# A change to a kernel

A Trainium2 kernel in raw Bass. Each change is traced through the code before it is run; then its result is given, and at the end why.

## The inputs

From the reference program:

~~~python
D_MODEL = 1024
BATCH = 1
SEQ = 512
DEPTH = 1
N_MIXERS = 2
N_META = 16
FOX_HEADS = 16
FOX_HEAD_DIM = D_MODEL // FOX_HEADS
FOX_Q_BLOCK = 128
HGRN_EXPAND = 128
HGRN_HEADS = D_MODEL // HGRN_EXPAND
HGRN_DK = HGRN_EXPAND
HGRN_DV = D_MODEL // HGRN_HEADS
HGRN_CHUNK = 64
FFN_HIDDEN = -(-8 * D_MODEL // (3 * 256)) * 256
N_FOX = (DEPTH + N_MIXERS - 1) // N_MIXERS
N_HGRN = DEPTH // N_MIXERS
EPS = 1e-6
CHUNK = 64
D_CONV = D_MODEL
CONV_K = 31
SSM_EXPAND = 2
D_INNER = SSM_EXPAND * D_MODEL
SSM_HEADDIM = 64
SSM_HEADS = D_INNER // SSM_HEADDIM
SSM_GROUPS = 4
SSM_HPG = SSM_HEADS // SSM_GROUPS
SSM_STATE = 128
SSM_CONV_K = 4
N_BRANCHES = 2
IN_GLU = 2 * D_CONV
IN_Z = D_INNER
IN_XBC = D_INNER + 2 * SSM_GROUPS * SSM_STATE
IN_DT = SSM_HEADS
IN_GATE = N_BRANCHES * D_MODEL
D_IN_PROJ = IN_GLU + IN_Z + IN_XBC + IN_DT + IN_GATE
MOE_GROUPS = 8
MOE_EXPERTS_PER_GROUP = 8
N_EXPERTS = MOE_GROUPS * MOE_EXPERTS_PER_GROUP
MOE_TOP_K = 2
D_FF_EXPERT = D_MODEL // 2
def setup_inputs(seed=0):
    out = dict(first_inputs(seed))
    for name, value in second_inputs(seed + 1).items():
        if name != "x":
            out[name + "_2"] = value
    return out
def setup_inputs(seed=0):
    import zlib
    import numpy as np
    out = dict(_drawn_inputs(seed))
    spreads = {}
    factors = {'attn_norm': 6.557,
     'ffn_norm': 3.544,
     'fox_q_norm': 8.0,
     'fox_k_norm': 8.0,
     'b_ada_2': 2.958,
     'norm1_g_2': 7.913,
     'cv_dw_b_2': 8.0,
     'cv_ln_g_2': 8.0,
     'cv_ln_b_2': 8.0,
     'ssm_conv_b_2': 8.0,
     'd_skip_2': 168.803,
     'ssm_norm_g_2': 8.0,
     'norm2_g_2': 6.317,
     'b_grp_2': 8.0,
     'b_er_2': 8.0,
     'final_g_2': 23.86}
    for name, (base, spread) in spreads.items():
        noise = np.random.default_rng([zlib.crc32(name.encode()), seed]).standard_normal(out[name].shape)
        drawn = base * np.exp(spread * noise) if base else spread * noise
        out[name] = jnp.asarray(drawn.astype(out[name].dtype))
    for name, factor in factors.items():
        out[name] = (out[name] * factor).astype(out[name].dtype)
    return out
~~~

## The kernel

This version passes the check below. Parts that the changes do not touch are left out, as marked.

~~~python
from collections import namedtuple
from contextlib import ExitStack
import numpy as np
import concourse.bass as bass
from concourse import mybir
F32 = mybir.dt.float32
U32 = mybir.dt.uint32
I32 = mybir.dt.int32
F32R = mybir.dt.float32r
ALU = mybir.AluOpType
ACT = mybir.ActivationFunctionType
AX = mybir.AxisListType.X
T = 512
NM = 16
L = T + NM
# ... lines 16 to 23 left out
CONST_COLS = [("ident", 128), ("ones", 128), ("bones", 128), ("ustrict", 128), ("cmask", 128), ("smask", 128),
              ("iota8", 8), ("iota64", 64), ("tok", 4), ("eps", 1), ("sel4", 1), ("sel16", 16), ("half", 1), ("val", 8), ("one_eps", 2), ("eps2", 1), ("zero", 8)]
PARAM_COLS = [("attn_norm", 8), ("ffn_norm", 8), ("final_norm", 8), ("qg", 1), ("kg", 1), ("bf", 1), ("norm1", 8),
# ... lines 27 to 36 left out
PO, PN = offsets(PARAM_COLS)
# ... lines 38 to 41 left out
DMA_SEMS = ["const", "in0", "in1", "in2", "in3", "param", "ol", "c_d", "nck0", "nck1", "w0", "w1", "w2", "w3", "m0", "m1", "m2", "m3", "m4",
            "spill", "sgs0", "sgs1", "yspill", "ysp0", "ysp1", "y01", "ymix", "sgb", "x2b", "rw", "n2d0", "n2d1", "scat",
            "xg0", "xg1", "yo0", "yo1", "g2", "g2b", "acs_d", "ab0", "ab1", "ab2", "out"]
SEMS = ["sq", "sq_used", "dg", "lo_p", "lo_d", "hn", "hnm", "hn_hi", "sc", "gr_hi", "gr_lo", "gr_used",
        "nsq", "nrm", "lp_d", "lp_a", "cscan", "nckm", "qk", "sdone", "pmax", "pexp", "prec", "pnorm", "pv", "o_hi", "o_lo",
        "fn", "fn_hi", "hid_hi", "hid_lo", "x2", "n1", "n1_hi", "uzero", "cv", "xbc", "bc", "alog", "acs",
        "tk_d", "tk2", "cvc", "cvn", "cv_s", "cv_hi", "xs", "cb", "mrel", "mexp", "mm", "xd", "yg", "yl",
        "y_hi", "mx", "x2r", "m_hi", "m_lo", "n2s", "n2", "rt_d", "rt_a", "wk", "ohs", "kp", "ovi", "slot", "list", "asn",
        "xt", "sl", "ht", "fc_a", "fc_d", "res", "dve_c"]
LOOP_SEMS = ["load", "gather", "xt", "xtc", "h", "hc", "ht", "silu", "mul", "y", "yc", "store", "next", "end", "pad"]
Use = namedtuple("Use", "bank n full free ap")
# ... lines 53 to 55 left out
class Banks:
    def __init__(self, ps, full, free):
        self.ps, self.full, self.free = ps, full, free
        self.turn, self.count, self.uses = 0, [0] * 8, {}
    def take(self, *key, bank=None, skip=()):
        if bank is None:
            while self.turn % 8 in skip:
                self.turn += 1
            bank = self.turn % 8
            self.turn += 1
        assert key not in self.uses, key
        self.uses[key] = Use(bank, self.count[bank], self.full[bank], self.free[bank], self.ps[:, bank, :])
        self.count[bank] += 1
# ... lines 69 to 73 left out
    def wait_ge(self, sem, value):
        if self.seen.get(id(sem), 0) < value:
            self.seen[id(sem)] = value
            self.engine.wait_ge(sem, value)
class Count:
    def __init__(self, sem):
        self.sem, self.n = sem, 0
    def next(self):
        self.n += 1
        return self.sem
def norm_at(stage, j):
    if stage == "k":
        return (j - 5 if j > 4 else None), (j - 4 if j >= 4 else None)
    if stage == "v":
        return (3 + j if j < 5 else None), (4 + j if j < 4 else None)
    if stage == "q":
        return (6 + j if j >= 2 else None), (7 + j if j >= 1 else None)
    return 14 + j, (15 if j == 0 else None)
def conv_tiles(q):
    out = [(what, nt) for nt in (2 * q, 2 * q + 1) for what in ("ua", "ub")]
    return out + [(what, nt) for what in ("xbc", "cg") for nt in (2 * q, 2 * q + 1)]
def state_tiles():
    out = [("xbc", 8 + j) for j in range(4)]
    for g in range(4):
        z = [("z", 4 * g + i) for i in range(4)]
        x = [("xbc", 12 + 4 * g + j) for j in range(4)] if g < 3 else [("eg", nt) for nt in range(NG, 8)]
        out += z[0:3] + x[0:2] + z[3:4] + x[2:4]
# ... lines 101 to 109 stand in the diff
            for seg in range(2 if done < 8 else 1):
                t("nm", done, seg, skip=skip)
    t("x")
    t("xq")
    t("xb")
    t("xm")
    for c in range(2):
        if c:
            t("km", c)
        for nt in range(4 * c, 4 * c + 4):
            t("k", nt)
            norm("k", nt)
            if nt == 1:
                t("km", 0)
        t("ks", c)
        ada(c)
    t("f", 0)
    t("f", 1)
    for c in range(2):
        t("vm", c)
        for tt in range(4):
            t("v", c, tt)
        held = {ps("v", c, tt).bank for tt in range(4)}
        for kk in range(4):
            norm("v", 4 * c + kk, held)
        t("vs", c)
        ada(2 + c)
    for nt in range(8):
        t("q", nt)
        norm("q", nt)
        if nt % 4 == 3:
            ada(4 + nt // 4)
    for nt in range(8):
        t("g", nt)
        if nt < 2:
            norm("g", nt)
        if nt == 1:
            ada(6)
    ps.before = list(ps.count)
    for m in range(32 + 3):
        if 2 <= m < 34:
            t("t", m - 2, bank=4)
            t("tm", m - 2, bank=7)
        if m >= 3 and (m - 3) % 4 == 0:
            t("o", (m - 3) // 4, bank=6)
# ... lines 155 to 163 stand in the diff
            t("hg", nt)
            t("hu", nt)
            if nt in (1, 3, 5):
# ... lines 167 to 173 stand in the diff
    taps = {6, 7}
    for q in range(4):
        for what, nt in conv_tiles(q):
            t(what, nt, skip=taps)
        if q == 0:
            t("dt", skip=taps)
        if q == 1:
            t("dtt", skip=taps)
    t("red", skip=taps)
    held = taps | {ps("red").bank}
    for tt in range(4):
        t("bt", tt, skip=held)
    t("eg", 0, skip=held)
    t("acc", skip=held)
    t("eg", 1, skip=held)
    t("sb", skip=held)
    t("eg", 2, skip=held)
    t("sc", skip=held)
    t("eg", 3)
    t("ln")
    t("lnb")
    t("eg", 4)
    t("eg", 5)
    for nt in range(8):
        t("co", nt)
    for j in range(4):
# ... lines 200 to 206 left out
            t("xt", g, c)
        for c in range(3):
            t("st", g, c)
        t("z", p + 2)
        t("yo", p)
        t("yd", p)
        t(*(("xbc", n) if g < 3 else ("eg", NG)))
        if g > 0:
            t("gn", g - 1)
        t("yo", p + 1)
        t("yd", p + 1)
        if g > 0:
            t("gnb", g - 1)
        t(*(("xbc", n + 1) if g < 3 else ("eg", NG + 1)))
        t("z", p + 3)
        t("yo", p + 2)
        t("yd", p + 2)
        if g < 3:
            t("xbc", n + 2)
            t("xbc", n + 3)
        t("yo", p + 3)
        t("yd", p + 3)
    t("gn", 3)
    t("gnb", 3)
    t("rx")
    for nt in range(8):
# ... lines 233 to 239 stand in the diff
    for tt in range(4):
        for half in range(2):
            t("tok", tt, half, "n2")
    for tt in range(4):
        if tt == 2:
            t("pos")
        for half in range(2):
            t("tok", tt, half, "h2", skip={ps("pos").bank} if tt > 1 else ())
    t("list")
    t("ov")
    def gather(q):
        t("mx", q, 0)
        t("mx", q, 1)
    gather(0)
    for n in range(NE + 2):
        if n < NE:
            if n % 2 == 0 and n + 2 < NE:
                gather(n // 2 + 1)
            t("mh", n)
        if 1 <= n <= NE:
            t("mt", n - 1)
        if n >= 2:
            t("my", n - 2)
def weight_table(a, RG, RR, wf, wdt, sem):
    loads, grans, filled = [], [], [0, 0]
    def load(*parts):
# ... lines 266 to 268 left out
        for off, (nk, n), src in parts:
# ... lines 270 to 279 left out
    def rows(w, c0):
# ... lines 281 to 300 left out
    def ada(n):
        ap = load((0, (8, 512), wrows(a["w_ada"], 0, 8, 512 * n, 512)))
        ada_load[n] = (len(loads) - 1, ap.rearrange("p (k n) -> p k n", k=8))
# ... lines 304 to 307 left out
    ada(0)
    rows(fw, 2048)
    ada(1)
    rows(fw, 2560)
    ada(2)
    block(fw, 0)
    ada(3)
    block(fw, 512)
    ada(4)
    block(fw, 3072)
    ada(5)
    block(fw, 3584)
    ada(6)
    block(a["fox_w_out"], 0)
    block(a["fox_w_out"], 512)
    ada(7)
    for k0, n in HALVES:
        for nt in range(k0, k0 + n, 2):
            two(a["ffn_w_in"], 128 * nt, FH + 128 * nt)
            if nt < 8:
                ada(8 + nt // 2)
# ... lines 329 to 332 left out
    for q in range(4):
        for half in range(2):
            tiles(*[at[what] + 128 * nt for what, nt in conv_tiles(q)[4 * half:4 * half + 4]])
# ... lines 336 to 353 left out
    for t, (_, raw) in enumerate(grans):
        _, nk, n = raw.shape
# ... lines 356 to 359 left out
def granule_uses(ps, gr_used):
# ... lines 361 to 367 left out
    for nt in range(8):
        whole("k", nt)
    whole("f", 0)
    for c in range(2):
        for _ in range(3):
# ... lines 373 to 375 left out
        for nt in range(8):
            whole(what, nt)
    for half, (k0, nk) in enumerate(HALVES):
        for nt in range(k0, k0 + nk):
            whole("hg", nt)
            whole("hu", nt)
        for c in range(2):
            for _ in range(4):
                partly()
            for j in range(4):
                whole("fo", half, 4 * c + j)
# ... lines 387 to 391 left out
    for nt in range(NG):
        whole("eg", nt)
    for nt in range(8):
# ... lines 395 to 397 left out
    for c in range(2):
        for _ in range(4):
# ... lines 400 to 402 left out
    for nt in range(8):
        whole("mo", nt)
    return out
def build_program(nc, a):
    with ExitStack() as ctx:
# ... lines 408 to 410 left out
        free = [ctx.enter_context(nc.semaphore(f"free{b}")) for b in range(8)]
# ... lines 412 to 424 left out
        PS = ctx.enter_context(nc.psum_tensor("ps", [128, 8, 512], F32))
        RR = parts["ring_r"]
        PSF = PS[:, :, :].rearrange("p a b -> p (a b)")
        ps = Banks(PS, full, free)
# ... lines 429 to 435 left out
        def pc(name, k):
            at, _ = PO[name]
            return PR[:, at + k:at + k + 1]
# ... lines 439 to 452 left out
        last_gran = {ld: t for t, (ld, _) in enumerate(grans)}
        TMP = [SCR[:, 0:528], SCR[:, 528:1056]]
# ... lines 455 to 458 left out
        hT = view(0, 8, L)
        hnH, hnL = parts_at(4224, 8), parts_at(25984, 8)
        hnm = cols(CBM[:, 0:256], 8)
        kT, v = view(8448, 8, L), view(13696, 4, D)
        vm = view(31184, 1, D)[0:NM, 0, :]
        qT, gT = view(17792, 8, T), view(21888, 8, T)
        oH, oL = parts_at(8448, 8)[:, :, 0:T], parts_at(17792, 8)
        FL = view(30656, 4, L)[0:16]
# ... lines 467 to 470 left out
        PTM = [view(6832 + 256 * i, 2, 128)[0:NM] for i in range(2)]
# ... lines 472 to 495 left out
        ymix2, x2b, y01, SG = view(24576, 8, T), view(0, 8, T), view(8192, 8, T), view(20480, 8, T)
# ... lines 497 to 499 left out
        n2 = view(27648, 8, T)
# ... lines 501 to 544 left out
        for i, (name, nk) in enumerate([("x", 8), ("fn", 8), ("fin", 16), ("ln", 8)] + [(("gn", g), 4) for g in range(4)] + [("n2", 8)]):
            sums[name] = (at, at - i)
            at += nk
        diags = {name: i + 2 for i, name in enumerate(["x", "fn", "fin", "ln", ("gn", 0), ("gn", 1), ("gn", 2), ("gn", 3), "rx", "n2"])}
        on_dve = {"x": (0, 1, 3, 5, 7), "fn": (1, 3, 5, 7), "n1": tuple(range(8)), "ln": (1, 3, 5, 7), "y": tuple(range(1, 16, 2))}
        lows, n_lows = {}, {"lo_p": 0, "lo_d": 0}
        for name, nk in (("x", 8), ("fn", 8), ("n1", 8), ("ln", 8), ("y", 16)):
# ... lines 552 to 555 left out
        def released(i):
# ... lines 557 to 565 left out
            n = [n for n, (ld, _) in ada_load.items() if ld == i][0]
            return [(ps("ada", n).full, ps("ada", n).n + 1)]
# ... lines 568 to 575 left out
        before9 = [[ld.value for ld in loads if ld.slot is s] for _, s in ring9]
# ... lines 577 to 590 left out
        XF = Split(fH, fL, lambda k: lows["fn", k])
        XH = [Split(hidH, hidL, lambda k, k0=k0: (sem["hid_lo"], k0 + k + 1)) for k0, _ in HALVES]
# ... lines 593 to 598 left out
        def pe(e):
# ... lines 600 to 620 left out
            def pair(uses, X, k0=0, first=True, last=True):
                gs = [granule() for _ in uses]
# ... lines 623 to 626 left out
                for k in range(nk):
                    w.wait_ge(*X.ready(k0 + k))
                    for use, (_, wh, wl) in zip(uses, gs):
# ... lines 630 to 634 left out
            def filler(out, n):
                for _ in range(n):
# ... lines 637 to 644 left out
            def sum_row(name, j, nk, off=0):
                rows0, _ = sums[name]
                u = ps(*name) if type(name) is tuple else ps(name)
                w.wait_ge(sem["sq"], rows0 + j + 1)
                if j == 0:
                    w.wait_ge(u.free, u.n)
                    if name == "x":
                        w.wait_ge(ps("xq").free, ps("xq").n)
                for tt in range(4):
                    rows = TMP[j % 2][:, off + 128 * tt:off + 128 * tt + 128]
                    out, by = u.ap[:, tt:tt + 1], ones[:, 0:1]
                    if name == "fin":
                        both = u.ap[:, 0:8].rearrange("p (s t) -> p t s", s=2)[:, tt, :]
                        out, by = (both, C("one_eps")) if j % 2 == 0 else (u.ap[:, 4 + tt:5 + tt], by)
                    m = e.matmul(out, rows, by, start=j == 0 and tt == 0, stop=False)
                if name == "x":
                    m = e.matmul(ps("xq").ap[0:NM, 0:1], TMP[j % 2][:, 0:NM], ones[:, 0:1], start=j == 0, stop=j == nk - 1)
                    if j == nk - 1:
                        m.then_inc(ps("xq").full, 1)
                if j == nk - 1:
                    n = 8 if name == "fin" else 4
                    m = e.matmul(u.ap[:, 0:n], ones[0:1, :], C("zero", 0, 1)[:, 0:n], start=False, stop=True)
                m.then_inc(u.full if j == nk - 1 else sem["sq_used"], 1)
            def sum_rows(name, nk, off=0):
                for j in range(nk):
                    sum_row(name, j, nk, off)
# ... lines 671 to 675 left out
            def ada(n):
                u, u2 = ps("ada", n), ps("adb", n)
                i, aw = ada_load[n]
                w.wait_ge(loads[i].slot, loads[i].value)
                w.wait_ge(sem["sc"], 1)
                w.wait_ge(u.free, u.n)
                for k in range(8):
                    g = k % 4
                    m = e.matmul(u.ap[32 * g:32 * g + 32], SC[:, k:k + 1].broadcast_to([128, 32]), aw[:, k, :], start=k < 4, stop=k >= 4)
                m.then_inc(u.full, 1)
                w.wait_ge(u.free, u.n + 1)
                w.wait_ge(u2.free, u2.n)
                for j in range(4):
                    m = e.matmul(u2.ap[:, j:j + 1], ADAP[:, j * 128:(j + 1) * 128], C("sel4"), start=True, stop=True)
                m.then_inc(u2.full, 1)
# ... lines 691 to 707 left out
            sum_rows("x", 8, NM)
# ... lines 709 to 711 left out
            e.matmul(u.ap[:, 0:NM], ones[0:NM, :], RST[0:NM, T:L], start=True, stop=True).then_inc(u.full, 1)
            fill(5, "k", 0)
            pair([ps("k", 0), ps("k", 1)], XN)
            for c in range(2):
# ... lines 716 to 725 left out
                ada(c)
# ... lines 727 to 730 left out
            for k in range(8):
                m = e.matmul(u.ap[0:16, :NM], wf[:, k, :], hnm[:, k, 0:NM], start=k == 0, stop=k == 7)
            m.then_inc(u.full, 1)
            for c in range(2):
                ld = grans[9 + 4 * c][0]
                meta(ps("vm", c), ld, RG[:, (ld % 2) * WC:(ld % 2 + 1) * WC].rearrange("p (k n) -> p k n", k=8))
                for kk in range(4):
                    _, wh, wl = granule()
# ... lines 739 to 757 left out
                ada(2 + c)
            for nt in range(8):
                whole("q", nt, X=XN)
                head_norm("q", nt)
                if nt % 4 == 3:
                    ada(4 + nt // 4)
            for nt in range(8):
# ... lines 765 to 767 left out
                if nt == 1:
                    ada(6)
            def scores(m):
                i, qt = divmod(m, 4)
                ln = NM + 128 * (qt + 1)
# ... lines 773 to 783 left out
            def transposes(m):
# ... lines 785 to 787 left out
                for hh in range(2):
                    for j in range(m % 4 + 1):
                        ins = e.transpose(PS[:, 4 + hh, j * 128:(j + 1) * 128], PB[m % 3][hh][:, NM + 128 * j:NM + 128 * (j + 1)], ident)
# ... lines 791 to 793 left out
                for hh in range(2):
                    ins = e.transpose(u.ap[0:NM, hh * 128:(hh + 1) * 128], PB[m % 3][hh][:, 0:NM], ident)
# ... lines 796 to 800 left out
                    w.wait_ge(u.free, u.n)
                for ut in (ps("t", m), ps("tm", m)):
                    w.wait_ge(ut.free, ut.n + 1)
                if m == 0:
                    w.wait_ge(ps("vs", 1).free, ps("vs", 1).n + 1)
                    for tt in range(4):
                        w.wait_ge(ps("v", 1, tt).free, ps("v", 1, tt).n + 1)
                for j in range(-1, qt + 1):
                    for hh in range(2):
                        h = 2 * i + hh
                        out = u.ap[64 * hh:64 * hh + 64, qt * 128:(qt + 1) * 128]
                        if j < 0:
                            ins = e.matmul(out, vm[:, 64 * h:64 * h + 64], PTM[m % 2][:, hh, :], start=True, stop=False)
                        else:
                            ins = e.matmul(out, v[:, j, 64 * h:64 * h + 64], PT[m % 2][:, hh, j * 128:(j + 1) * 128], start=False, stop=j == qt)
                ins.then_inc(pv_done(m)[0], 1)
            for b in range(8):
                w.wait_ge(free[b], ps.before[b])
            for m in range(32 + 3):
                if m < 32:
                    scores(m)
                    filler(PS[64:128, 7, 0:256], (2, 0, 0, 1)[m % 4])
                if 2 <= m < 34:
                    transposes(m - 2)
                if m >= 3:
                    values(m - 3)
            for nt in range(8):
# ... lines 828 to 834 stand in the diff
            pair([ps("hg", 0), ps("hu", 0)], XF)
            for half, (k0, nk) in enumerate(HALVES):
                for nt in range(k0, k0 + nk):
                    if nt > 0:
                        whole("hg", nt, X=XF)
                        whole("hu", nt, X=XF)
                    if nt in (1, 3, 5):
                        ada(9 + nt // 2)
                for c in range(2):
                    for r in (0, 8):
# ... lines 845 to 851 stand in the diff
            def conv_sum(k):
                u = ps("red")
                w.wait_ge(sem["cv"], k + 1)
                if k == 0:
                    w.wait_ge(u.free, u.n)
                m = e.matmul(u.ap, ones, cv[:, k, :], start=k == 0, stop=k == 7)
                if k == 7:
                    m.then_inc(u.full, 1)
            pair([ps(*key) for key in conv_tiles(0)[0:2]], X1)
            for q in range(4):
                for key in conv_tiles(q)[0 if q else 2:]:
                    whole(*key, X=X1)
                if q == 0:
                    whole("dt", X=X1, m=32)
                if q == 1:
                    ud, u = ps("dt"), ps("dtt")
                    w.wait_ge(ud.free, ud.n + 1)
                    w.wait_ge(u.free, u.n)
                    for c in range(4):
                        m = e.transpose(u.ap[:, c * 32:c * 32 + 32], dtT[:, c * 128:(c + 1) * 128], C("ident", 0, 32)[:, 0:32])
                    m.then_inc(u.full, 1)
            for tt in range(4):
                u = ps("bt", tt)
                w.wait_ge(u.free, u.n)
                w.wait_ge(sem["bc"], 4)
                for g in range(4):
                    m = e.transpose(u.ap[:, g * 128:(g + 1) * 128], Bf[:, g, tt * 128:(tt + 1) * 128], ident)
# ... lines 879 to 905 left out
            sum_rows("ln", 8)
# ... lines 907 to 933 left out
            def group_sum(g):
                for k in range(4):
                    sum_row(("gn", g), k, 4)
# ... lines 937 to 961 left out
                whole("z", 4 * g + 2, X=X1)
                pair_b(g, 0)
                n = 12 + 4 * g
                whole(*(("xbc", n) if g < 3 else ("eg", NG)), X=X1)
                if g > 0:
                    group_sum(g - 1)
                pair_b(g, 1)
                if g > 0:
                    spread(("gn", g - 1), "gnb", g - 1)
                whole(*(("xbc", n + 1) if g < 3 else ("eg", NG + 1)), X=X1)
                whole("z", 4 * g + 3, X=X1)
                pair_b(g, 2)
                if g < 3:
                    for j in range(2, 4):
                        whole("xbc", n + j, X=X1)
                pair_b(g, 3)
            group_sum(3)
            fill(2, "gnb", 3)
            spread(("gn", 3), "gnb", 3)
            spread("rx", "rx")
            fill(4, "so", 0)
            pair([ps("so", 0), ps("so", 1)], XY[1], last=False)
            for c in range(2):
                for r in (1, 0):
                    for j in range(2 if (c, r) == (0, 1) else 0, 4):
                        u = ps("so", 4 * c + j)
# ... lines 988 to 994 stand in the diff
            w.wait_ge(sem["rw"], 16)
            w.wait_ge(u.free, u.n)
            for k in range(8):
                w.wait_ge(sem["n2"], k + 1)
                m = e.matmul(u.ap[0:72], RW[:, k, :], n2[:, k, :], start=k == 0, stop=k == 7)
            m.then_inc(u.full, 1)
            u, u2 = ps("lg"), ps("lgt")
            w.wait_ge(u.free, u.n + 1)
            w.wait_ge(u2.free, u2.n)
            for tt in range(4):
                m = e.transpose(u2.ap[:, 128 * tt:128 * tt + 72], LGT[:, tt * 128:(tt + 1) * 128], C("ident", 0, 72)[:, 0:72])
            m.then_inc(u2.full, 1)
            def by_token(tt, what, src):
                for half in range(2):
                    u = ps("tok", tt, half, what)
                    w.wait_ge(u.free, u.n)
                    for j in range(4):
                        m = e.transpose(u.ap[:, j * 128:(j + 1) * 128], src[:, 4 * half + j, tt * 128:(tt + 1) * 128], ident)
                    m.then_inc(u.full, 1)
            for tt in range(4):
                by_token(tt, "n2", n2)
            by_token(0, "h2", x2b)
            by_token(1, "h2", x2b)
            u = ps("pos")
            w.wait_ge(sem["ohs"], 1)
            w.wait_ge(u.free, u.n)
# ... lines 1021 to 1023 left out
            by_token(2, "h2", x2b)
            by_token(3, "h2", x2b)
# ... lines 1026 to 1037 left out
            def rows(q):
                i = q % 2
                w.wait_ge(sem[f"xg{i}"], 16 * (q // 2 + 1))
                for half in range(2):
                    u = ps("mx", q, half)
                    w.wait_ge(u.free, u.n)
                    for j in range(4):
                        k = 4 * half + j
# ... lines 1046 to 1079 left out
            rows(0)
            for n in range(NE + 2):
                if n < NE:
                    if n % 2 == 0 and n + 2 < NE:
                        rows(n // 2 + 1)
# ... lines 1085 to 1124 left out
        def act(e):
# ... lines 1126 to 1146 left out
            def square_row(name, k, src, n, gain=1.0):
                rows0, sums0 = sums[name]
                if k >= 2:
                    w.wait_ge(sem["sq_used"], sums0 + k - 1)
                e.activation(TMP[k % 2][:, :n], src, ACT.Square, scale=gain).then_inc(sem["sq"], 1)
# ... lines 1152 to 1157 left out
            def head_norm(stage, j):
# ... lines 1159 to 1164 left out
                if new is not None:
                    if new < 8:
                        x, n, u = kT[:, new, :], L, ps("k", new)
# ... lines 1168 to 1178 left out
            def ada(n):
                to_adap(ps("ada", n), ps("adb", n))
            e.dma_start(CS[:, :], a["consts"]).then_inc(sem["const"], 16)
            for i in range(4):
                e.dma_start(hT[:, 2 * i:2 * i + 2, :], a["xT"][:, 2 * i:2 * i + 2, :]).then_inc(sem[f"in{i}"], 16)
            e.dma_start(PR[:, :], a["params"]).then_inc(sem["param"], 16)
            for k in range(8):
                w.wait_ge(sem[f"in{k // 2}"], 16)
                square_row("x", k, hT[:, k, :], L)
# ... lines 1188 to 1190 left out
            evict(ST[0:NM, 4:5], u, ACT.Sqrt, src=u.ap[0:NM, 0:1], scale=1.0 / D, bias=C("eps", 0, NM))
            split_to(1)
            for k in range(8):
                w.wait_ge(sem["hn"], k + 1)
                e.activation(hnH[:, k, :], TMP[k % 2][:, NM:L], ACT.Copy).then_inc(sem["hn_hi"], 1)
# ... lines 1196 to 1198 left out
            for c in range(2):
# ... lines 1200 to 1202 left out
                for nt in range(4 * c, 4 * c + 4):
                    next_tile()
                    evict(kT[:, nt, NM:L], ps("k", nt), ACT.Copy)
# ... lines 1206 to 1208 left out
                ada(c)
            next_tile()
            u = ps("f", 0)
            evict(FL[:, 0, NM:L], u, ACT.Identity, src=u.ap[0:16], bias=P("bf", 0, 16))
            u = ps("f", 1)
            evict(FL[:, 0, 0:NM], u, ACT.Identity, src=u.ap[0:16, :NM], bias=P("bf", 0, 16))
            w.wait_ge(sem["lp_d"], 1)
            e.activation(FL[:, 1, :], FL[:, 1, :], ACT.Exp).then_inc(sem["lp_a"], 1)
            for c in range(2):
# ... lines 1218 to 1225 left out
                ada(2 + c)
            for nt in range(8):
# ... lines 1228 to 1230 left out
                if nt % 4 == 3:
                    ada(4 + nt // 4)
            for nt in range(8):
                next_tile()
                evict(gT[:, nt, :], ps("g", nt), ACT.Sigmoid)
                if nt < 2:
                    head_norm("g", nt)
                if nt == 1:
                    ada(6)
            for m in range(32 + 3):
                if m < 32:
                    ln = NM + 128 * (m % 4 + 1)
                    for hh in range(2):
                        pb, n = PB[m % 3][hh][:, :ln], 2 * m + hh
                        w.wait_ge(sem["pmax"], n + 1)
                        e.activation(pb, pb, ACT.Exp, bias=NMX[:, n:n + 1], accum_out=SUM[:, n:n + 1]).then_inc(sem["pexp"], 1)
                if 2 <= m < 34:
                    u = ps("t", m - 2)
                    at = 128 * ((m - 2) % 4 + 1)
                    if m >= 4:
                        w.wait_ge(*pv_done(m - 4))
                    w.wait_ge(u.full, u.n + 1)
                    evict(PT[m % 2][:, :, 0:at], u, ACT.Copy, src=PS[:, 4:6, 0:at])
                    u = ps("tm", m - 2)
                    evict(PTM[m % 2], u, ACT.Copy, src=cols(u.ap[0:NM, 0:256], 2))
                if m >= 3 and (m - 3) % 4 == 3:
                    i = (m - 3) // 4
# ... lines 1258 to 1277 stand in the diff
                    if nt >= 4:
                        w.wait_ge(sem["hid_lo"], nt - 3)
                    evict(HTM[nt % 4], ps("hg", nt), ACT.Silu)
                    next_tile()
                    u = ps("hu", nt)
                    w.wait_ge(u.free, u.n + 1)
                    if nt == HALVES[1][0]:
                        uf = ps("fo", 0, 7)
                        w.wait_ge(uf.full, uf.n + 1)
# ... lines 1287 to 1299 stand in the diff
            w.wait_ge(u.full, u.n + 1)
            e.activation(ST[:, 4:8], u.ap[:, 4:8], ACT.Sqrt, scale=1.0 / D, bias=C("eps2"))
            evict(ST[:, 8:12], u, ACT.Sqrt, src=u.ap[:, 0:4], scale=1.0 / D, bias=C("eps"))
            w.wait_ge(sem["x2"], 8)
            e.dma_start(a["x2_d"], x2).then_inc(sem["spill"], 16)
            for k in range(8):
                w.wait_ge(sem["n1"], k + 1)
                e.activation(n1H[:, k, :], TMP[k % 2][:, :T], ACT.Identity, bias=modcol(0, k)).then_inc(sem["n1_hi"], 1)
            def silu_bc(nt):
                w.wait_ge(sem["xbc"], nt + 1)
                x = (Bf, Cf)[nt // 4][:, nt % 4, :]
                e.activation(x, x, ACT.Silu).then_inc(sem["bc"], 1)
            def raw_xbc(n):
                next_tile()
                evict(RAW[n % 4 if n < 8 else n % 2][:, 3:3 + T], ps("xbc", n), ACT.Copy)
            for q in range(4):
                w.wait_ge(sem["uzero"], 1)
                for nt in (2 * q, 2 * q + 1):
                    next_tile()
                    next_tile()
                    evict(u_rows[:, nt, 30:UW], ps("ua", nt), ACT.Sigmoid)
                if q >= 2:
                    for nt in (2 * q - 4, 2 * q - 3):
                        silu_bc(nt)
                if q == 3:
                    w.wait_ge(sem["lp_d"], 2)
                    e.activation(TK[:, 1, :], TK[:, 1, :], ACT.Exp).then_inc(sem["lp_a"], 1)
# ... lines 1327 to 1359 left out
            for k in range(8):
                w.wait_ge(sem["cvc"], k + 1)
                square_row("ln", k, cv[:, k, :], T)
# ... lines 1363 to 1368 left out
            for k in range(9):
                if k < 8:
                    w.wait_ge(sem["cvn"], k + 1)
                    e.activation(cv[:, k, :], cv[:, k, :], ACT.Silu, scale=pc("lng", k), bias=pc("lnb", k)).then_inc(sem["cv_s"], 1)
# ... lines 1373 to 1403 left out
            def group_norm(g):
                for k in range(4):
                    w.wait_ge(sem["yg"], 4 * g + k + 1)
                    square_row(("gn", g), k, yT[:, (4 * g + k) % 8, :], T)
# ... lines 1408 to 1447 left out
                    silu_x(g + 1, 1)
                    raw_xbc(14 + 4 * g)
                    raw_xbc(15 + 4 * g)
                if 0 < g < 3:
                    store_y(g - 1)
            group_norm(3)
            last = ps("gnb", 3)
            w.wait_ge(sem["yl"], 16)
            w.wait_ge(sem["ysp0"], 16)
            w.wait_ge(sem["ysp1"], 16)
            w.wait_ge(last.full, last.n + 1)
            e.dma_start(y01, a["y01_d"]).then_inc(sem["y01"], 16)
            e.dma_start(ymix2, a["ymix_d"]).then_inc(sem["ymix"], 16)
            e.dma_start(SG[:, 0:NG, :], a["sg_d"][:, 0:NG, :]).then_inc(sem["sgb"], 16)
            e.dma_start(x2b, a["x2_d"]).then_inc(sem["x2b"], 16)
            for k in range(8):
                e.activation(yH[1][:, k, :], yT[:, k, :], ACT.Copy).then_inc(sem["y_hi"], 1)
            w.wait_ge(sem["y01"], 16)
            for k in range(8):
                e.activation(yH[0][:, k, :], y01[:, k, :], ACT.Copy).then_inc(sem["y_hi"], 1)
            for c in range(2):
                for _ in range(8):
                    next_tile()
                for j in range(4):
                    nt = 4 * c + j
                    w.wait_ge(sem["mx"], nt + 1)
# ... lines 1474 to 1483 stand in the diff
                e.activation(n2[:, k, :], n2[:, k, :], ACT.Identity, bias=modcol(3, k)).then_inc(sem["n2"], 1)
            u = ps("lg")
            evict(LGT, u, ACT.Copy, src=u.ap[0:72])
            def by_token(tt, what):
                for half in range(2):
                    u = ps("tok", tt, half, what)
                    if what == "n2":
                        dst = n2t[tt % 2].rearrange("t (k p) -> t p k", k=8)[:, 64 * half:64 * half + 64, :]
                        evict(dst, u, ACT.Copy, src=u.ap.rearrange("t (p k) -> t p k", k=8))
                    else:
                        evict(h2t[:, tt, 512 * half:512 * half + 512], u, ACT.Copy)
            def store_rows(tt):
                u = ps("tok", tt, 1, "n2")
                w.wait_ge(u.free, u.n + 1)
                e.dma_start(a["n2_d"][tt * 128:(tt + 1) * 128, :], n2t[tt % 2]).then_inc(sem[f"n2d{tt % 2}"], 16)
            by_token(0, "n2")
            store_rows(0)
            w.wait_ge(sem["rt_d"], 1)
            e.activation(eg, eg, ACT.Exp).then_inc(sem["rt_a"], 1)
            by_token(1, "n2")
            store_rows(1)
            for tt in (2, 3):
                w.wait_ge(sem[f"n2d{tt % 2}"], 16)
                by_token(tt, "n2")
                store_rows(tt)
            for tt in range(4):
# ... lines 1510 to 1519 left out
            u = ps("adb", 11)
# ... lines 1521 to 1557 left out
        def dve(e):
# ... lines 1559 to 1580 left out
            def head_norm(stage, j):
# ... lines 1582 to 1585 left out
                x, gain, n = (kT[:, i, :], pc("kg", 0), L) if k else (qT[:, i - 8, :], pc("qg", 0), T)
# ... lines 1587 to 1589 left out
            def mod(n):
                u = ps("adb", n)
# ... lines 1592 to 1617 left out
            e.memset(hnm[:, :, NM:32], 0.0).then_inc(d.next(), 1)
# ... lines 1619 to 1622 left out
            e.reciprocal(ST[0:NM, 4:5], ST[0:NM, 4:5]).then_inc(d.next(), 1)
            last()
            diagonal(ST[:, 0:4])
            e.tensor_scalar(RST[0:NM, T:L], C("ident", 0, NM)[:, 0:NM], ST[0:NM, 4:5], None, ALU.mult).then_inc(sem["dg"], 1)
# ... lines 1627 to 1629 left out
            def low_x(k):
                if k in on_dve["x"]:
                    low("x", k, hnL[:, k, :], TMP[k % 2][:, NM:L], hnH[:, k, :], sem["hn_hi"], k + 1)
            for k in range(8):
                if k >= 2:
                    w.wait_ge(*lows["x", k - 2])
                e.scalar_tensor_tensor(TMP[k % 2][:, NM:L], hT[:, k, NM:L], pc("attn_norm", k), ub.ap, ALU.mult, ALU.mult).then_inc(sem["hn"], 1)
                e.scalar_tensor_tensor(hnm[:, k, 0:NM], hT[:, k, 0:NM], pc("attn_norm", k), um.ap[:, 0:NM], ALU.mult, ALU.mult).then_inc(sem["hnm"], 1)
# ... lines 1638 to 1644 left out
            e.tensor_scalar(pc("qg", 0), pc("qg", 0), 0.125, None, ALU.mult).then_inc(d.next(), 1)
            for c in range(2):
# ... lines 1647 to 1650 left out
                e.tensor_copy(kT[:, 4 * c:4 * c + 4, 0:NM], cols(u.ap[:, 0:64], 4)).then_inc(u.free, 1)
# ... lines 1652 to 1659 left out
            e.tensor_tensor_scan(cT, C("ones", 0, 16)[:, 0:1].broadcast_to([16, L]), FL[:, 1, :], 0.0, ALU.mult, ALU.subtract).then_inc(sem["cscan"], 1)
# ... lines 1661 to 1677 left out
            for m in range(32 + 3):
                if m < 32:
                    i, qt = divmod(m, 4)
                    ln = NM + 128 * (qt + 1)
# ... lines 1682 to 1706 left out
            for nt in range(8):
                u = ps("op", nt)
                w.wait_ge(u.full, u.n + 1)
                e.tensor_tensor(hT[:, nt, NM:L], hT[:, nt, NM:L], u.ap, ALU.add).then_inc(u.free, 1)
# ... lines 1711 to 1714 left out
            r = factors(ps("fn"), ub, ST[:, 0:4])
            def low_fn(k):
                if k in on_dve["fn"]:
                    low("fn", k, fL[:, k, :], TMP[k % 2][:, :T], fH[:, k, :], sem["fn_hi"], k + 1)
            for k in range(8):
                if k >= 2:
                    w.wait_ge(*lows["fn", k - 2])
                e.scalar_tensor_tensor(TMP[k % 2][:, :T], hT[:, k, NM:L], pc("ffn_norm", k), r, ALU.mult, ALU.mult).then_inc(sem["fn"], 1)
                if k >= 1:
                    low_fn(k - 1)
            w.wait_ge(sem["fn"], 8)
            e.sem_inc(ub.free, 1)
            low_fn(7)
            for half, (k0, nk) in enumerate(HALVES):
# ... lines 1729 to 1736 left out
                for nt in range(8):
                    u = ps("fo", half, nt)
                    if half == 1:
                        w.wait_ge(ps("fo", 0, nt).free, ps("fo", 0, nt).n + 1)
                    w.wait_ge(u.full, u.n + 1)
                    e.tensor_tensor(hT[:, nt, NM:L], hT[:, nt, NM:L], u.ap, ALU.add).then_inc(u.free, 1)
                    if half == 1:
                        w.wait_ge(u.free, u.n + 1)
                        e.tensor_scalar(x2[:, nt, :], hT[:, nt, NM:L], pc("final_norm", nt), None, ALU.mult).then_inc(sem["x2"], 1)
            u = ps("adb", 3)
# ... lines 1747 to 1752 left out
            r = factors(ps("fin"), ub, ST[:, 4:12])
# ... lines 1754 to 1767 left out
            def short_conv(n, dsts, sums):
                for i in range(4):
                    for j, (dst, acc) in enumerate(zip(dsts, sums)):
                        nt = n + j
                        raw, s0 = RAW[nt % 4 if nt < 8 else nt % 2], PO["scw"][0] + 4 * (16 + nt if nt < 8 else nt - 8)
                        if i == 0:
                            u = ps("xbc", nt)
                            w.wait_ge(u.free, u.n + 1)
                            m = e.tensor_scalar(acc, raw[:, 0:T], PR[:, s0:s0 + 1], pc("scb", 16 + nt if nt < 8 else nt - 8), ALU.mult, ALU.add)
# ... lines 1777 to 1780 left out
            u = ps("fin")
# ... lines 1782 to 1795 left out
            for q in range(4):
# ... lines 1797 to 1804 left out
                for i in range(31):
                    for nt, acc in zip(pair, accs):
                        w0 = PO["cvw"][0] + 31 * nt + i
                        if i == 0:
                            w.wait_ge(ps("ub", nt).free, ps("ub", nt).n + 1)
                            m = e.tensor_scalar(acc, u_rows[:, nt, 0:T], PR[:, w0:w0 + 1], pc("cvb", nt), ALU.mult, ALU.add)
# ... lines 1811 to 1867 left out
            def pair_b(g, i):
# ... lines 1869 to 1879 left out
                e.scalar_tensor_tensor(y, xsf[:, i, :], pc("dsk", p), u2.ap, ALU.mult, ALU.add).then_inc(u2.free, 1)
# ... lines 1881 to 1886 left out
            def group_norm(g):
                ub = ps("gnb", g)
                r = factors(ps("gn", g), ub, ST[:, 0:4])
                for k in range(4):
                    p = 4 * g + k
                    w.wait_ge(sem["yg"], p + 1)
                    e.scalar_tensor_tensor(yT[:, p % 8, :], yT[:, p % 8, :], pc("sng", p), r, ALU.mult, ALU.mult).then_inc(sem["yl"], 1)
# ... lines 1894 to 1897 left out
            def rows(g, j):
# ... lines 1899 to 1911 left out
            rows(0, 0)
            rows(0, 2)
            for g in range(4):
# ... lines 1915 to 1939 left out
                if g < 3:
                    rows(g + 1, 0)
# ... lines 1942 to 1944 left out
                if g < 3:
                    rows(g + 1, 2)
# ... lines 1947 to 1952 left out
            for nt in range(8):
# ... lines 1954 to 1963 left out
                w.wait_ge(sem["x2b"], 16)
                w.wait_ge(ps("rx").full, ps("rx").n + 1)
                e.tensor_tensor(x2b[:, nt, :], x2b[:, nt, :], ps("rx").ap, ALU.mult).then_inc(sem["x2r"], 1)
            w.wait_ge(sem["x2r"], 8)
            e.sem_inc(ps("rx").free, 1)
            for nt in range(8):
                u = ps("mo", nt)
                w.wait_ge(u.full, u.n + 1)
                e.scalar_tensor_tensor(x2b[:, nt, :], u.ap, modcol(2, nt), x2b[:, nt, :], ALU.mult, ALU.add).then_inc(u.free, 1)
# ... lines 1973 to 1976 left out
            r = factors(ps("n2"), ub, ST[:, 0:4])
            for k in range(8):
                u = ps("mo", k)
                w.wait_ge(u.free, u.n + 1)
                e.scalar_tensor_tensor(n2[:, k, :], x2b[:, k, :], SC[:, k:k + 1], r, ALU.mult, ALU.mult).then_inc(sem["n2s"], 1)
# ... lines 1982 to 2052 left out
            e.scalar_tensor_tensor(YF, u.ap[:, 0:NE], C("half"), EMPTY, ALU.add, ALU.add).then_inc(d.next(), 1)
# ... lines 2054 to 2117 left out
            def rows(q):
# ... lines 2119 to 2122 left out
                for half in range(2):
                    u = ps("mx", q, half)
                    w.wait_ge(u.full, u.n + 1)
                    e.tensor_copy(XT[i][:, 4 * half:4 * half + 4, :], cols(u.ap, 4)).then_inc(u.free, 1)
            rows(0)
            for n in range(NE + 2):
                if n < NE and n % 2 == 0 and n + 2 < NE:
                    rows(n // 2 + 1)
# ... lines 2131 to 2169 left out
        def pool(e):
# ... lines 2171 to 2178 left out
            def tiles(n):
                for _ in range(n):
# ... lines 2181 to 2194 left out
            normed_low("x", 8, lambda k: hnL[:, k, :], lambda k: TMP[k % 2][:, NM:L], lambda k: hnH[:, k, :], sem["hn_hi"])
# ... lines 2196 to 2205 left out
            for m in range(32 + 3):
                if 1 <= m < 33:
                    ln = NM + 128 * ((m - 1) % 4 + 1)
# ... lines 2209 to 2218 left out
            normed_low("fn", 8, lambda k: fL[:, k, :], lambda k: TMP[k % 2][:, :T], lambda k: fH[:, k, :], sem["fn_hi"])
# ... lines 2220 to 2237 left out
            def rows(q):
# ... lines 2239 to 2252 left out
            for tt in range(4):
                for half in range(2):
                    for what in ("n2", "h2"):
                        u = ps("tok", tt, half, what)
                        w.wait_ge(u.full, u.n + 1)
            rows(0)
            rows(1)
            for n in range(NE + 2):
                if n % 2 == 0 and n + 4 < NE:
                    rows(n // 2 + 2)
# ... lines 2263 to 2279 left out
        def sp(e):
# ... lines 2281 to 2284 left out
            def spread(p):
# ... lines 2286 to 2296 left out
                rows = a["acs_d"].rearrange("(o h) n -> o h n", o=1)
                e.dma_start(MB[p % 3], rows[:, 2 * p:2 * p + 2].broadcast_to([128, 2, T])).then_inc(done, 16)
                for hh in range(2):
                    e.dma_start(EB[p % 3][64 * hh:64 * hh + 64, :], a["acs_d"][2 * p + hh:2 * p + hh + 1].broadcast_to([64, T])).then_inc(done, 16)
            for i, ld in enumerate(loads):
# ... lines 2302 to 2309 left out
                if i == 16:
# ... lines 2311 to 2313 left out
                    for p in range(8):
                        if p >= 2:
                            w.wait_ge(sem["sdone"], 4 * (p - 1))
                        for at, c0, n in ((0, 0, 400), (400, NM, T)):
# ... lines 2318 to 2321 left out
            for i, (what, ex) in enumerate(use_order):
                ap, s, _ = matrix(what, ex)
# ... lines 2324 to 2326 left out
                elif i < 9:
                    u = ps("mo", 7)
                    w.wait_ge(u.full, u.n + 1)
                    if i == 8:
                        for half in range(2):
                            for kind in ("n2", "h2"):
                                u = ps("tok", 3, half, kind)
# ... lines 2334 to 2372 left out
def shape_constants():
# ... lines 2374 to 2390 left out
    put("half", np.where(i[:, None] < 64, -1.0, 1023.0))
# ... lines 2392 to 2395 left out
def lay_params(x):
    p = np.zeros((128, PN), np.float32)
    def put(name, v, rows=128):
        at, n = PO[name]
        p[:rows, at:at + n] = v
# ... lines 2401 to 2403 left out
    put("final_norm", col(x["final_norm"]))
# ... lines 2405 to 2425 left out
def arrays(x):
    xt = np.concatenate([x["meta_tokens"], x["x"][0]], axis=0)
    return {
        "consts": shape_constants(),
        "params": lay_params(x),
        "xT": np.ascontiguousarray(xt.T.reshape(8, 128, L).transpose(1, 0, 2)),
# ... lines 2432 to 2437 left out
def declare(nc, arr):
    a = {k: nc.dram_tensor("in_" + k, v.shape, mybir.dt.from_np(v.dtype), kind="ExternalInput").ap() for k, v in arr.items()}
    a["out"] = nc.dram_tensor("out_0", (T, D), F32, kind="ExternalOutput").ap()
    for name, shape, dt in (("c_d", (16, L), F32), ("acs_d", (32, T), F32), ("x2_d", (128, 8, T), F32), ("ymix_d", (128, 8, T), F32), ("y01_d", (128, 8, T), F32), ("sg_d", (128, 8, T), F32), ("n2_d", (T, D), F32), ("g2_d", (1, D), F32),
# ... lines 2442 to 2453 left out
~~~

## The check

Each version is built for the chip and then run in the instruction-level simulator with its race detector on. The run must end, and the outputs must be finite and agree with the reference within bounds. A version can fail by a data race, a semaphore race, a deadlock, NaN or inf, wrong values, a read of memory that it has not written, or a refusal by the build. The simulator fills memory that was never written with NaN and refuses most reads of bytes that still belong to an earlier tile.

## Change 1, to the kernel above

~~~diff
--- before.py
+++ after.py
@@ -101,9 +101,9 @@
     return out
 def bank_table(ps):
     t = ps.take
-    def ada(n):
-        t("ada", n)
-        t("adb", n)
+    def ada(n, skip=()):
+        t("ada", n, skip=skip)
+        t("adb", n, skip=skip)
     def norm(stage, j, skip=()):
         done = norm_at(stage, j)[0]
         if done is not None:
@@ -155,9 +155,10 @@
     ps.turn = 0
     for nt in range(8):
         t("op", nt)
+        if nt == 2:
+            t("fn")
         if nt % 4 == 3:
-            ada(7 + nt // 4)
-    t("fn")
+            ada(7 + nt // 4, {ps("fn").bank})
     t("fnb")
     for half, (k0, nk) in enumerate(HALVES):
         for nt in range(k0, k0 + nk):
@@ -167,7 +168,8 @@
                 ada(9 + nt // 2)
         for nt in range(8):
             t("fo", half, nt)
-    t("fin")
+            if half == 1 and nt == 4:
+                t("fin")
     t("finb")
     for j in range(2):
         t("taps", j, bank=6 + j)
@@ -233,7 +235,8 @@
         t("so", nt, skip={ps("rx").bank})
     for nt in range(8):
         t("mo", nt)
-    t("n2")
+        if nt == 2:
+            t("n2")
     t("n2b")
     t("lg")
     t("lgt")
@@ -828,7 +831,10 @@
                 whole("op", nt, X=XO)
                 if nt % 4 == 3:
                     ada(7 + nt // 4)
-            sum_rows("fn", 8)
+                if nt >= 2:
+                    sum_row("fn", nt - 2, 8)
+            sum_row("fn", 6, 8)
+            sum_row("fn", 7, 8)
             fill(2, "fnb")
             spread("fn", "fnb")
             fill(4, "hg", 0)
@@ -845,7 +851,13 @@
                         for j in range(4):
                             u = ps("fo", half, 4 * c + j)
                             tile(u.ap, XH[half], u, k0=r, first=r == 0, last=r == 8)
-            sum_rows("fin", 16)
+                            i = 8 * c + r // 2 + j
+                            rows = {9: 0, 10: 1, 11: 2, 12: 3, 14: 4, 15: 5}
+                            if half == 1 and i in rows:
+                                sum_row("fin", 2 * rows[i], 16)
+                                sum_row("fin", 2 * rows[i] + 1, 16)
+            for j in range(12, 16):
+                sum_row("fin", j, 16)
             fill(2, "finb")
             spread("fin", "finb")
             fill(4, *conv_tiles(0)[0])
@@ -988,7 +1000,10 @@
                         tile(u.ap, XY[r], u, first=r == 1, last=r == 0)
             for nt in range(8):
                 whole("mo", nt, X=XM)
-            sum_rows("n2", 8)
+                if nt >= 2:
+                    sum_row("n2", nt - 2, 8)
+            sum_row("n2", 6, 8)
+            sum_row("n2", 7, 8)
             fill(2, "n2b")
             spread("n2", "n2b")
             u = ps("lg")
@@ -1258,20 +1273,24 @@
                     u = ps("o", i)
                     w.wait_ge(u.free, u.n + 1)
                     e.activation(oH[:, i, :], gT[:, i, :], ACT.Copy).then_inc(sem["o_hi"], 1)
+            def square_after(u, name, k, src):
+                w.wait_ge(u.free, u.n + 1)
+                square_row(name, k, src, T)
             for nt in range(8):
                 next_tile()
                 if nt % 4 == 3:
                     ada(7 + nt // 4)
-            def hidden_rows(name, src, u_of):
-                for k in range(8):
-                    u = u_of(k)
-                    w.wait_ge(u.free, u.n + 1)
-                    square_row(name, k, src(k), T)
-            hidden_rows("fn", lambda k: hT[:, k, NM:L], lambda k: ps("op", k))
+                if nt >= 2:
+                    square_after(ps("op", nt - 2), "fn", nt - 2, hT[:, nt - 2, NM:L])
+            for k in (6, 7):
+                square_after(ps("op", k), "fn", k, hT[:, k, NM:L])
             root(ps("fn"), "fn", D)
             for k in range(8):
                 w.wait_ge(sem["fn"], k + 1)
                 e.activation(fH[:, k, :], TMP[k % 2][:, :T], ACT.Copy).then_inc(sem["fn_hi"], 1)
+            def squares_fin(k):
+                square_after(ps("fo", 1, k), "fin", 2 * k, hT[:, k, NM:L])
+                square_row("fin", 2 * k + 1, hT[:, k, NM:L], T, pc("final_norm", k))
             for half, (k0, nk) in enumerate(HALVES):
                 for nt in range(k0, k0 + nk):
                     next_tile()
@@ -1287,13 +1306,12 @@
                     e.activation(hidH[:, nt - k0, :], HTM[nt % 4], ACT.Copy).then_inc(sem["hid_hi"], 1)
                     if nt in (1, 3, 5):
                         ada(9 + nt // 2)
-                for _ in range(16):
+                for i in range(16):
                     next_tile()
-            for k in range(8):
-                u = ps("fo", 1, k)
-                w.wait_ge(u.free, u.n + 1)
-                square_row("fin", 2 * k, hT[:, k, NM:L], T)
-                square_row("fin", 2 * k + 1, hT[:, k, NM:L], T, pc("final_norm", k))
+                    if half == 1 and i in (8, 9, 10, 11, 14):
+                        squares_fin(min(i - 8, 4))
+            for k in (5, 6, 7):
+                squares_fin(k)
             e.activation(ST[:, 12:13], C("eps"), ACT.Sqrt)
             u = ps("fin")
             w.wait_ge(sem["dg"], diags["fin"] - 1)
@@ -1474,10 +1492,10 @@
                     e.activation(mH[:, nt, :], ymix2[:, nt, :], ACT.Copy).then_inc(sem["m_hi"], 1)
             for nt in range(8):
                 next_tile()
-            for k in range(8):
-                u = ps("mo", k)
-                w.wait_ge(u.free, u.n + 1)
-                square_row("n2", k, x2b[:, k, :], T)
+                if nt >= 2:
+                    square_after(ps("mo", nt - 2), "n2", nt - 2, x2b[:, nt - 2, :])
+            for k in (6, 7):
+                square_after(ps("mo", k), "n2", k, x2b[:, k, :])
             root(ps("n2"), "n2", D)
             for k in range(8):
                 w.wait_ge(sem["n2s"], k + 1)
~~~

### Trace

1. Hunks in diff order.
 - `ada` in the bank table gains `skip`.
 - `t("fn")` moves to after `op` 2, and `ada(7)`/`ada(8)` skip its bank.
 - `t("fin")` moves to after `fo(1,4)`.
 - `t("n2")` moves to after `mo` 2.
 - PE: the `fn`, `fin` and `n2` sum rows are interleaved with the `op`, `fo` (half 1) and `mo` tiles.
 - ACT: squares into `TMP[0/1]` are interleaved in the same three phases. `hidden_rows` is replaced by `square_after`, and `squares_fin` is new. Semaphores touched are `sq`, `sq_used`, and the banks' `full`/`free`.

2. Banks from `ps.turn = 0`.
 - `op` 0..2 take 0, 1, 2; `fn` takes 3; `op3` takes 4; `ada7`/`adb7` take 5, 6; `op4` takes 7; `op5..7` take 0, 1, 2.
 - The turn is then 11, bank 3, which is skipped. So `ada8` is 4, `adb8` is 5 and `fnb` is 6.
 - Does any use in the `op` phase land on the open `fn` bank? None does. Without the skip `ada8` would have taken it and PE would have waited for itself.
 - The next use of bank 3 is `ada9` (turn 19), after `hg1`/`hu1`, long after `root` has read `fn`.

3. PE/ACT order in the `op` phase.
 - PE at nt=2: `whole("op",2)`, then row 0. It needs `sq` row 0, which ACT issues at nt=2 after `next_tile()` and the wait for `op0` free. DVE frees `op0` without needing anything later.
 - At nt=3 PE does op3, `ada(7)`, row 1. ACT does `next_tile`, `ada(7)`, square 1. Both have ada before the row, so the crosswise wait inside `ada` (`u.free, u.n + 1`) is met.
 - At nt=4 ACT square 2 waits `sq_used >= sums0+1`, which PE gave at nt=2.
 - At nt=7 ACT square 5 needs row 3 consumed, and PE consumed it at nt=5. PE at nt=7 does op7, `ada(8)`, row 5. Rows 6 and 7 follow on both sides. No cycle.

4. Does the earlier write of `TMP` in the `op` phase hit a live reader?
 - Square 0 waits for `op0` free. `op0` contracts all eight `oH`/`oL` chunks, so the attention transposes and values that produced them were complete.
 - The x-stage readers of TMP fed the k, v, q and g tiles, earlier still. The source `hT[:, k, NM:L]` is read after DVE's add, whose completion is `u.free`, and no later `op` step writes chunk k.

5. `fn` accumulation: `start` is set only for j==0, tt==0, which clears the bits of bank 3 in the written quadrants. Other columns then overwrite on first write and add afterwards. The Trainium skill's PSUM page limits that clear to the output's bank and quadrants, so the interleaved `op` and `ada` starts in other banks leave the open `fn` sum alone.

6. Banks for `fin`.
 - The `hg` tiles begin at turn 15. `hg`/`hu` take 44 turns in both halves, ada 9..11 take 6, and `fo(0,*)` takes 8, so `fo(1,0)` is turn 73.
 - `fo(1,0..4)` take banks 1, 2, 3, 4, 5. `fin` is turn 78, bank 6. `fo(1,5..7)` take 7, 0, 1, and `finb` takes 2.
 - `fo(1,7)` shares bank 1 with `fo(1,0)`, complete at tile i=4 and freed by DVE; it is first written at i=11. The previous bank 6 use (turn 70) is a late `hg`/`hu` tile, freed before the hidden data was ready.

7. Hand run of the `fin` rows, with i = 8c + r//2 + j. `fo(1,k)` completes at i=4..7 for k=0..3 and at i=12..15 for k=4..7.
 - ACT makes pair 0 at i=8, pair 1 at 9, pair 2 at 10, pair 3 at 11, pair 4 at 14, and 5, 6, 7 after the loop.
 - PE consumes pairs 0..3 at i=9..12, pair 4 at 14, pair 5 at 15, and rows 12..15 afterwards.
 - Pair 1 on ACT at i=9: row 2 needs `sums0+1`, row 3 needs `sums0+2`; PE gives both after tile 9. Tile 9's granule is split by an ACT `next_tile` already issued. Pairs 2 and 3 repeat this one trip later.
 - Pair 4 at ACT i=14 needs `fo(1,4)` full (PE i=12) and pair 3 consumed (PE i=12). PE then proceeds through 13 and 14.
 - PE at i=15 needs pair 5, which ACT issues after its `next_tile` 15; that needs `fo(1,5)` (PE i=13) and pair 4 consumed (PE i=14). Pairs 6 and 7 need PE i=14 and 15 plus rows 10..13 in turn.
 - Every wait points backwards, as long as `next_tile` waits only on a granule PE has already passed; its body is left out.

8. Row coverage: the dict gives 0..11 and the tail 12..15, each once and in order. `sq` rises in ACT order with the same stage order as `sums`. The odd `fin` rows go to columns 4..7, the even ones to both, unchanged.

9. TMP in the `fo` phase.
 - The location of `HTM` is left out; suppose it shares `SCR`. `squares_fin(0)` waits `fo(1,0)` free, and that tile's r=8 part needed the last hidden chunks through `hid_lo`, so the readers of `HTM` that produced them had finished.
 - The `fn` values in TMP were read by `low_fn` and the pool before `XF` was ready. Rows 0 and 1 have no `sq_used` wait, but the `fn` rows were consumed before `fn.full`.

10. Rotation after `fin`. The conv tiles skip {6,7} and now start at bank 3.
 - `taps` 0 on bank 6 is taken after `fin`, so its count includes it; the taps code is left out.
 - 34 takes lead to `red` on bank 1. `bt` takes 2..5, `eg0` 0, `acc` 2, `eg1` 3, `sb` 4, `eg2` 5, `sc` 0, `eg3` 1.
 - Now `eg3` waits for `red` to be freed. Does that free depend on PE's later `ln` rows? `red` is full at `conv_sum(7)`. The printed ACT square waits on `cvc`, not the reverse, so no printed dependence returns to PE. DVE's lines there are left out.

11. `n2` banks are mo0..2 = b..b+2, `n2` = b+3, mo3..7 = b+4..b+8. Only `mo7` reuses mo0's bank. `n2b` is b+1, `lg` b+2, and `lgt` b+3 waits for the root read. PE and ACT rows follow the step 3 pattern without ada.
 - `square_after(ps("mo", k), ...)` reads x2b after DVE's add increments the bank. TMP is idle, since mo0 needed all of XM, which follows `gn` 3.

12. Names and operands: `square_after` is defined in `act` before its three uses, and `squares_fin` before its loop. No printed line still calls `hidden_rows`. Operands and shapes are as before.

13. Weighing. No printed line leads to a fault. The riskiest access is the `fin` interleave, where PE and ACT wait on each other within one tile; it closes through `rows = {9: 0, 10: 1, 11: 2, 12: 3, 14: 4, 15: 5}` set against `i in (8, 9, 10, 11, 14)`. What remains is the rotated banks in unseen phases. The forecast is that the version passes.

Verdict before the run: it passes the check (chance of passing: 84 in 100).

### Result

The version passed the check. It also gave the right result on a Trainium2 chip.

## Why change 1 passed

A near version deadlocked:

~~~text
DeadlockException: Deadlock detected!
simulate(): machine quiescent with 51 timeline(s) still parked — deadlock:
  core 0 I-11538: parked on SemWait { wait: SyncWait { sync_type: semaphore, id: 239, ant_name: Some("full3"), wait_mode: sem_ge_imm, wait_value: Some(13), wait_reg: None }, receive_overhead_ns: 8 }
  core 0 I-125: parked on SemWait { wait: SyncWait { sync_type: semaphore, id: 154, ant_name: Some("gr_lo"), wait_mode: sem_ge_imm, wait_value: Some(45), wait_reg: None }, receive_overhead_ns: 0 }
[cut]
~~~

From that version to this one:

~~~diff
--- before.py
+++ after.py
@@ -102,7 +102,7 @@
 def bank_table(ps):
     t = ps.take
-    def ada(n):
-        t("ada", n)
-        t("adb", n)
+    def ada(n, skip=()):
+        t("ada", n, skip=skip)
+        t("adb", n, skip=skip)
     def norm(stage, j, skip=()):
         done = norm_at(stage, j)[0]
@@ -159,5 +159,5 @@
             t("fn")
         if nt % 4 == 3:
-            ada(7 + nt // 4)
+            ada(7 + nt // 4, {ps("fn").bank})
     t("fnb")
     for half, (k0, nk) in enumerate(HALVES):
~~~

The version holds because no bank taken while the `fn` sum is open is the bank of `fn`. From `ps.turn = 0`, `op` 0..2 take banks 0, 1, 2, `fn` takes 3, `op3` 4, `ada7`/`adb7` 5 and 6, and `op4..7` take 7, 0, 1, 2. The next turn is bank 3. `ada(7 + nt // 4, {ps("fn").bank})` passes over it, so `ada8` and `adb8` get 4 and 5.

The near version lacks that skip, so `ada8` gets bank 3. On PE at nt=7, `ada(8)` runs before row 5 and waits `w.wait_ge(u.free, u.n)`. That free follows the read of `fn`, which needs `fn` full. `fn` becomes full only at row 7, which PE issues later. PE therefore waits on its own later work.

The message shows a wait for `full3` to reach 13, which is bank 3. Likely it is a reader of `fn` or of `ada8`; the engine is not named. The wait for `gr_lo` to reach 45 is likely a knock-on from the stalled PE.

The deciding rule comes from the code: a bank's next use waits for the release of its previous use, so no engine may take the bank of a sum whose remaining rows it issues later.

The trace in hindsight. Step 2 decided it: it found bank 3, the skip, and that without it "PE would have waited for itself". The near run bears this out.

Step 12 is false on "before its three uses": `square_after` is called at five places, two for `op`, one inside `squares_fin`, and two for `mo`. The conclusion stands.

The turn counts, the `fin` pairing and the banks up to `eg3` recount correctly. Step 7 rested on the left-out body of `next_tile`, step 9 on a supposed place for `HTM`, and step 10 on left-out taps and DVE lines. The pass settles these for the simulator, and the chip run gave the right result.

To carry over. When a PSUM sum is opened earlier and its rows are interleaved with other tiles, list every bank taken in rotation until the last row. Check that none is the sum's own bank, since the engine issuing the rows would wait for a release that depends on its later rows.
